# A change to a kernel

A Trainium2 kernel in Tile. Each change is traced through the code before it is run; then its result is given, and at the end why.

## The inputs

From the reference program:

~~~python
D_MODEL = 1024
BATCH = 1
SEQ = 512
DEPTH = 1
CHUNK = 64
QBLK = 128
A_QBLK = CHUNK
HEAD_DIM = 64
A_HEADS = 8
A_DIM = A_HEADS * HEAD_DIM
IDX_HEADS = 8
IDX_DIM = 64
TOPK_MAX = 256
B_HEADS = 8
B_DIM = B_HEADS * HEAD_DIM
C_HEADS = 4
C_HEAD_DIM = 128
C_DIM = C_HEADS * C_HEAD_DIM
N_MEM = 256
N_BRANCH = 3
D_FF = ((8 * D_MODEL // 3 + 255) // 256) * 256
REL_BUCKETS = 32
REL_MAX_DIST = 128
EPS = 1e-6
SPLIT_SIZES = (A_DIM, A_DIM, A_DIM, IDX_HEADS * IDX_DIM, IDX_DIM, IDX_HEADS,
               B_DIM, B_DIM, B_DIM, C_DIM, N_BRANCH * D_MODEL)
N_IN = sum(SPLIT_SIZES)
DEPTH_2 = 2
N_A = DEPTH_2 // 2
N_B = DEPTH_2 - N_A
PLE_DIM = 256
ROPE_THETA = 10000.0
A_HEADS_2 = 4
A_DQK = 128
A_DV = 256
A_QK = A_HEADS_2 * A_DQK
A_VW = A_HEADS_2 * A_DV
A_CONV = 4
A_CHUNK = 64
A_COLS = 2 * A_QK + 3 * A_VW + 2 * A_HEADS_2
B_KV_HEADS = 4
B_HD = 128
DILATED_GROUPS = ((128, 1), (512, 4), (2048, 16))
B_GROUPS = len(DILATED_GROUPS)
B_QW = B_GROUPS * B_KV_HEADS * B_HD
def setup_inputs(seed=0):
    out = dict(first_inputs(seed))
    for name, value in second_inputs(seed + 1).items():
        if name != "x":
            out[name + "_2"] = value
    return out
def setup_inputs(seed=0):
    import zlib
    import numpy as np
    out = dict(_drawn_inputs(seed))
    spreads = {}
    factors = {'b_gate': 8.0,
     'g_mem': 8.0,
     'g_mix_post': 3.319,
     'g_ffn_pre': 3.147,
     'g_ffn_post': 4.719,
     'hnorm_a_2': 3.598,
     'norm_kv_2': 8.0,
     'knorm_2': 8.0,
     'norm_b_2': 8.0,
     'qnorm_b_2': 8.0,
     'ple_norm_2': 7.307}
    for name, (base, spread) in spreads.items():
        noise = np.random.default_rng([zlib.crc32(name.encode()), seed]).standard_normal(out[name].shape)
        drawn = base * np.exp(spread * noise) if base else spread * noise
        out[name] = __import__('jax').numpy.asarray(drawn.astype(out[name].dtype))
    for name, factor in factors.items():
        out[name] = (out[name] * factor).astype(out[name].dtype)
    return out
~~~

## The kernel

This version passes the check below. Parts that the changes do not touch are left out, as marked.

~~~python
import math
from contextlib import ExitStack
import numpy as np
import concourse.bass as bass
import concourse.tile as tile
from concourse import mybir
from concourse import bass_isa
F32 = mybir.dt.float32
F32R = mybir.dt.float32r
BF = mybir.dt.bfloat16
AF = mybir.ActivationFunctionType
OP = mybir.AluOpType
PSUM = bass.MemoryType.PSUM
RMAX = bass_isa.ReduceOp.max
T = 512
# ... lines 16 to 28 left out
NV = _o
# ... lines 30 to 35 left out
def constants():
    p = np.arange(128)[:, None]
    c = np.arange(128)[None, :]
    m = {
        "ident": (p == c), "ones": np.ones((128, 128)),
        "stickneg": np.where(p >= c, NEG, 0.0),
        "chunkneg": np.where((c // 64) > (p // 64), NEG, 0.0),
        "causneg": np.where(p > c, NEG, 0.0),
    }
# ... lines 45 to 53 stand in the diff
    d3 = np.where((c - p >= 0) & ((c - p) % 4 == 0), 0.0, NEG)
    late = np.concatenate([cos2, sin2, d1, d2, d3], axis=1)
    return np.ascontiguousarray(cst, np.float32), np.ascontiguousarray(late, np.float32)
def rel_bucket(rel):
    nb, max_exact = 16, 8
    n = np.abs(rel)
    large = max_exact + (np.log(np.maximum(n, 1).astype(np.float32) / np.float32(max_exact))
# ... lines 61 to 68 left out
class K:
    def __init__(s, ctx, tc, A, dbg=None):
        s.ctx, s.tc, s.nc, s.A = ctx, tc, tc.nc, A
# ... lines 72 to 74 left out
        s.ready, s.share, s.pool_share, s.hi_dve = {}, 0.0, 0.0, False
        s.b4 = None
    def pool(s, name, bufs=1, space=None, ctx=None):
        kw = {"space": space} if space is not None else {}
        return (ctx or s.ctx).enter_context(s.tc.tile_pool(name=name, bufs=bufs, **kw))
# ... lines 80 to 92 left out
    def act(s, out, in_, func, **kw):
        i = s.nc.scalar.activation(out, in_, func, **kw)
        s.after(i, s.fence)
        s.since.append(i)
    def mm(s, out, l, r, start=False, stop=False):
        s.nc.tensor.matmul(out, l, r, start=start, stop=stop, skip_group_check=True)
    def mm3(s, out, l, r, start=False, stop=False):
        s.mm(out, l[0], r[0], start=start)
        s.mm(out, l[0], r[1])
        s.mm(out, l[1], r[0], stop=stop)
    def pre(s, *spec):
        nc = s.nc
        u = len(s.order)
        s.order.append(spec)
        raw = s.wraw.tile([128, 1024], F32, name="wraw")
        for c in ((0, 512), (512, 1024)) if u == 0 else ((0, 1024),):
            nc.sync.dma_start(raw[:, c[0]:c[1]], s.A["W"][u][:, c[0]:c[1]])
        hi = s.whp.tile([128, 1024], F32R, name="wh")
        lo = s.wlp.tile([128, 1024], F32R, name="wl")
# ... lines 112 to 117 stand in the diff
            nc.vector.tensor_copy(hi, raw)
        else:
            nc.scalar.activation(hi, raw, AF.Copy)
        s.share += s.pool_share
        if s.share >= 1.0:
            s.share -= 1.0
            nc.gpsimd.tensor_tensor(lo, raw, hi.bitcast(F32), op=OP.subtract)
        else:
            nc.vector.tensor_tensor(lo, raw, hi.bitcast(F32), op=OP.subtract)
        s.ready[spec] = hi, lo
    def w(s, *spec):
        if spec not in s.ready:
            s.pre(*spec)
        return s.ready.pop(spec)
    def blk(s, u, b, m=128):
        return (u[0][:, b * m:(b + 1) * m], u[1][:, b * m:(b + 1) * m])
    def fm_g(s, spec, xs, evac, n=T, m=128, cut=3, view=False):
        u = s.w(*spec)
        ps = s.dps.tile([128, T], F32, name="dps")
        po = ps.rearrange("p (i c) -> p i c", i=4) if view else ps[:m, :n]
        for k in range(8):
            s.mm3(po, s.blk(u, k, m), (xs[0][:, k, :n], xs[1][:, k, :n]), k == 0, k == 7)
            if k == cut:
                yield
        evac(ps)
        yield
    def fm(s, *args, **kw):
        for _ in s.fm_g(*args, **kw):
            pass
    def fm4_g(s, wname, c0s, xs, evac, ks=range(8), mid=None, banks=None, view=False):
        with ExitStack() as c:
            if banks:
                pt = banks()
                pss = [pt[:, T * i:T * i + T] for i in range(4)]
            else:
                pp = s.b4 or s.pool("fm4", 4, PSUM, ctx=c)
                pss = [pp.tile([128, T], F32, name="b4") for _ in range(4)]
# ... lines 155 to 165 left out
            s.drain(g)
            for m in range(4):
                evac(m, pss[m])
    def fm4(s, *args, **kw):
        s.drain(s.fm4_g(*args, **kw))
# ... lines 171 to 173 left out
        for n, _ in enumerate(g):
# ... lines 175 to 178 left out
    def weave(main, fill):
        for n in main:
            for _ in range(n):
                next(fill, None)
    @staticmethod
    def drain(g):
        for _ in g:
            pass
    def split(s, hi, lo, src, scale=None):
        nc = s.nc
        if scale is None:
            nc.scalar.activation(hi, src, AF.Copy)
            nc.vector.tensor_tensor(lo, src, hi.bitcast(F32), op=OP.subtract)
        else:
            nc.scalar.activation(hi, src, AF.Copy, scale=scale)
            nc.vector.scalar_tensor_tensor(lo, src, scale, hi.bitcast(F32), op0=OP.mult, op1=OP.subtract)
    def vec(s, name, i=0):
        return s.vecs[:, VEC[name] + i:VEC[name] + i + 1]
    def cst(s, name):
        return s.csts[:, CST[name]:CST[name] + 128]
    def silu(s, z, ps, bc, gain=None):
        nc = s.nc
        nc.vector.tensor_tensor(z, ps, bc, op=OP.mult)
        e = s.tmp.tile([128, T], F32, name="t512")
        s.act(e, z, AF.Exp, scale=-1.0)
        s.act(e, e, AF.Ln, bias=1.0)
        s.act(e, e, AF.Exp, scale=-1.0)
        if gain is None:
            nc.vector.tensor_tensor(z, z, e, op=OP.mult)
        else:
            nc.vector.scalar_tensor_tensor(z, z, gain, e, op0=OP.mult, op1=OP.mult)
    def ssq(s, src, n=T, eng=None):
        nc = s.nc
        with ExitStack() as c:
            sqp = s.pool("sq", 2, ctx=c)
            acc = None
            for j in range(4):
                sq = sqp.tile([128, 2, T], F32, name="sq")[:, :, :n]
# ... lines 217 to 221 left out
            S = s.tmp.tile([128, T], F32, name="t512")[:, :n]
# ... lines 223 to 227 left out
            S[0] = s.ssp.tile([128, T], F32, name="ss")
            nc.scalar.activation(S[0], src, AF.Square)
        else:
            t = s.tmp.tile([128, T], F32, name="t512")
            nc.scalar.activation(t, src, AF.Square)
            nc.vector.tensor_tensor(S[0], S[0], t, op=OP.add)
    def colsum(s, hi, lo, pool=None):
        ps = pool.tile([128, T], F32, name="ops") if pool else s.aps.tile([128, T], F32, name="aps")
        s.mm(ps, s.onesr, hi, start=True)
        s.mm(ps, s.onesr, lo, stop=True)
        return ps
    def rstd_g(s, S, n, D, bcp=None, cols=True):
        nc = s.nc
        nt = n // 128
        ps = s.aps.tile([128, T], F32, name="aps")
        bc = (bcp or s.bcp).tile([128, T], F32, name="bc")
# ... lines 244 to 253 left out
        cl = (bcp or s.bcp).tile([128, 4], F32, name="cols")
        nc.gpsimd.tensor_tensor(cl[:, :nt], v[:, :nt], s.mhalf[:, :nt], op=OP.pow)
        yield
        ps2 = s.aps.tile([128, T], F32, name="aps")
# ... lines 258 to 269 left out
    def xsplit(s, src, g, n=T, to=None, ks=range(8)):
        hi, lo = to or s.xs
        for k in ks:
            s.split(hi[:, k, :n], lo[:, k, :n], src[:, k, :n], s.vec(g, k))
        return hi, lo
# ... lines 275 to 284 left out
        nc, A = s.nc, s.A
        s.ctx.enter_context(s.tc.manual_schedule(engines={mybir.EngineType.PE}))
        s.const = s.pool("const")
        s.wraw = s.pool("wraw", 2)
# ... lines 289 to 292 left out
        s.tmp = s.pool("tmp", 4)
        s.small = s.pool("small", 4)
        s.bcp = s.pool("bc", 2)
        s.ssp = s.pool("ss", 1)
        s.dps = s.pool("dps", 3, PSUM)
        s.aps = s.pool("aps", 1, PSUM)
        dr = s.pool("scratch", 1, bass.MemoryType.DRAM)
        s.pw = [dr.tile([128, 8, T], F32, name="pw%d" % l) for l in range(2)]
        s.xs = (xsp.tile([128, 8, T], F32R, name="xh"), xsp.tile([128, 8, T], F32R, name="xl"))
# ... lines 302 to 306 left out
        s.epsc = s.const.tile([128, 1], F32, name="epsc")
# ... lines 308 to 313 left out
        z = s.tmp.tile([128, T], F32, name="t512")
        s.nc.vector.memset(z, 0.0)
        z = z.bitcast(BF)
        ps = s.aps.tile([128, T], F32, name="aps")
        for _ in range(n):
            s.mm(ps, z[:, 0:128], z[:, 0:T], True, True)
    def mixers(s):
        nc, A = s.nc, s.A
        with ExitStack() as ph:
# ... lines 323 to 336 left out
            nc.vector.tensor_copy(s.onesr, s.cst("ones"))
            nc.vector.tensor_copy(s.identb, s.cst("ident"))
# ... lines 339 to 362 left out
            S = [None]
# ... lines 364 to 368 left out
    def post_ev(s, r, S, m, ps, prev=None):
# ... lines 370 to 378 left out
        bc, _ = s.rstd_from(S[0], T, 1024, cols=False)
        s.S = [None]
        for k in range(8):
            t = s.tmp.tile([128, T], F32, name="t512")
# ... lines 383 to 399 left out
    def up(s, *args):
        s.drain(s.up_g(*args))
# ... lines 402 to 404 left out
        us, pss = {}, {}
        def prods(m, ks):
            if m // 2 not in us:
                us[m // 2] = s.w("rows", wname, m // 2)
            if m not in pss:
                pss[m] = s.dps.tile([128, T], F32, name="dps")
            for k in ks:
                s.mm3(pss[m], s.blk(us[m // 2], 4 * (m % 2) + k), (yh[:, k], yl[:, k]), k == 0, k == 3)
# ... lines 413 to 423 left out
                    t = s.tmp.tile([128, T], F32, name="t512")
# ... lines 425 to 429 left out
    def tokmajor_g(s, xs, wspecs, evac, ntt=4):
        with ExitStack() as c:
            pp = s.b4 or s.pool("vps", ntt, PSUM, ctx=c)
            pss = [pp.tile([128, T], F32, name="b4") for _ in range(ntt)]
# ... lines 434 to 444 left out
    def stack(s, S, src):
        nc = s.nc
        for hh in range(2):
            r, o = slice(64 * hh, 64 * hh + 64), slice(64 - 64 * hh, 128 - 64 * hh)
            nc.scalar.activation(S[hh][r], src[r], AF.Copy)
            nc.vector.tensor_tensor(S[hh][o], src[r], S[hh][r].bitcast(F32), op=OP.subtract)
# ... lines 451 to 457 left out
    def dsa_mem(s, x, iqc):
        nc, A = s.nc, s.A
# ... lines 460 to 463 left out
        with ExitStack() as br:
# ... lines 465 to 469 left out
                t = s.tmp.tile([128, T], F32, name="t512")[:, :n]
# ... lines 471 to 473 left out
            with ExitStack() as c:
# ... lines 475 to 477 left out
                def ev(m, ps):
                    q = wk.tile([128, T], F32, name="q")
                    nc.vector.tensor_tensor(q, ps, s.bc, op=OP.mult)
                    s.stack(iqs[2 * m:2 * m + 2], q)
                def mid():
                    yield
                    S = s.ssq(x, eng=nc.gpsimd)
                    yield
                    yield
                    s.bc, s.cols = yield from s.rstd_g(S, T, 1024)
# ... lines 488 to 493 left out
                def ev(ps):
                    k32 = wk.tile([128, T], F32, name="q")
                    nc.vector.tensor_tensor(k32[0:64], ps[0:64], s.bc[0:64], op=OP.mult)
                    nc.vector.tensor_tensor(k32[64:128], ps[0:64], s.bc[0:64], op=OP.mult)
                    s.split(ikh, ikl, k32)
                    nc.vector.scalar_tensor_tensor(iwT, ps[64:72], 8 ** -0.5, s.bc[64:72], op0=OP.mult, op1=OP.mult)
# ... lines 500 to 512 left out
                    def ev(t, ps):
                        s.split(mv[0][:, t], mv[1][:, t], ps, mstat["c"][:, t:t + 1])
                    def mid():
                        mstat["b"], mstat["c"] = yield from s.rstd_g(Sm, 256, 1024, bcp=mp)
# ... lines 517 to 523 left out
                    pt = s.aps.tile([128, T], F32, name="aps")
# ... lines 525 to 550 left out
                s.drain(fill)
# ... lines 552 to 554 left out
            G = s.gp.tile([128, 8, T], F32, name="G")
            with ExitStack() as c:
# ... lines 557 to 564 left out
                def logits(h):
                    z = wk.tile([128, 2, T], F32, name="z")
                    for m in range(2):
                        zp = zps.tile([128, T], F32, name="zps")
                        s.mm3(zp, [k[:, h, 128 * m:128 * m + 128] for k in mk], cq[h], True, True)
                        nc.scalar.activation(z[:, m], zp, AF.Copy)
                    mx = s.tmp.tile([128, T], F32, name="t512")
# ... lines 572 to 581 left out
                    S = [w1.tile([128, T], F32R, name="S%d" % i) for i in range(2)]
# ... lines 583 to 590 left out
                    rd = s.tmp.tile([128, T], F32, name="t512")
                    s.act(rd, dp, AF.Ln)
                    s.act(rd, rd, AF.Exp, scale=-1.0)
                    y = s.y32.tile([128, T], F32, name="y32")
# ... lines 595 to 597 left out
                def main():
                    for h in range(4):
                        logits(h)
                        yield 4 if h else 3
                        if h:
                            values(h - 1)
                    yield 4
                    values(3)
                    yield 1
# ... lines 607 to 612 left out
                s.drain(fill)
# ... lines 614 to 627 left out
        for lo, n, ii in ((0, 512, (0,)), (512, 512, (1, 3)), (1024, 256, (2,))):
            ps = s.aps.tile([128, T], F32, name="aps")
# ... lines 630 to 636 left out
    def stick_branch(s, br):
        nc = s.nc
        s.mark("stick")
        s.pool_share, s.hi_dve = 1.0, True
# ... lines 641 to 646 left out
        def ev(t, ps):
            p = ps.rearrange("p (h d) -> p h d", h=8)
            s.split(v[:, t, :, 0:64], v[:, t, :, 64:128], p, s.cols[:, t:t + 1])
        s.drain(s.tokmajor_g(s.xs, ("tm", "w_in", 3144), ev))
        s.gates_sigmoid(2, s.GC)
        pr = s.prp
        wk = s.pool("bw", 3, ctx=br)
        w1 = s.pool("bw1", 1, ctx=br)
        zpp = s.pool("zps", 1, PSUM, ctx=br)
        ops = s.pool("ops", 1, PSUM, ctx=br)
        pairs, st, ys = {}, {}, {}
        def proj(j):
            QS = [pr.tile([128, T], F32R, name="S%d" % i) for i in range(2)]
            KH = pr.tile([128, 2, T], F32R, name="H")
            KL = pr.tile([128, T], F32R, name="L")
            pairs[j] = QS, KH, KL
            def evq(ps):
                q = s.tmp.tile([128, T], F32, name="t512")
# ... lines 665 to 667 left out
                k = s.tmp.tile([128, T], F32, name="t512")
# ... lines 669 to 672 left out
        def logits(h):
            j, hh = divmod(h, 2)
            QS, KH, KL = pairs[j]
# ... lines 676 to 701 left out
                ps = pool.tile([128, T], F32, name=("aps" if pool is s.aps else "dps"))
# ... lines 703 to 717 left out
                ys[j] = s.y32.tile([128, T], F32, name="y32")
            r = slice(64 * hh, 64 * hh + 64)
            t = s.tmp.tile([128, T], F32, name="t512")
# ... lines 721 to 752 left out
        s.drain(proj(0))
        u = s.up_g("w_up_c", s.yC[0], s.yC[1], s.GC, True)
        m = s.mask_g()
        for _ in range(3):
# ... lines 757 to 761 left out
        s.drain(f)
# ... lines 763 to 769 left out
            q = s.tmp.tile([128, T], F32, name="t512")
# ... lines 771 to 773 left out
            k = s.tmp.tile([128, T], F32, name="t512")
# ... lines 775 to 778 left out
    def dsa_branch(s, br):
        nc, A = s.nc, s.A
        s.mark("dsa")
        s.pool_share, s.hi_dve = 0.5, False
# ... lines 783 to 788 left out
        def ev(t, ps):
            s.split(v[:, t, :, 0:64], vl[:, t], ps.rearrange("p (h d) -> p h d", h=8), s.cols[:, t:t + 1])
        s.drain(s.tokmajor_g(s.xs, ("tm", "w_in", 1024), ev))
        s.gates_sigmoid(1, s.GB)
        wk = s.pool("aw", 2, ctx=br)
        w1 = s.pool("aw1", 1, ctx=br)
        zpp = s.pool("zps", 1, PSUM, ctx=br)
        ops = s.pool("ops", 1, PSUM, ctx=br)
        st, ys = {}, {}
# ... lines 798 to 817 left out
            mx = s.tmp.tile([128, T], F32, name="t512")
# ... lines 819 to 844 left out
                ys[j] = s.y32.tile([128, T], F32, name="y32")
            rd = s.tmp.tile([128, T], F32, name="t512")
# ... lines 847 to 856 left out
        def main():
# ... lines 858 to 863 left out
            s.drain(f)
# ... lines 865 to 869 left out
        def fill():
            yield from s.dsa_proj(1)
            yield from u
            st["y"], st["G"] = s.ynew(), s.gp.tile([128, 8, T], F32, name="G")
            g = s.gates_g(0, st["G"])
            yield from s.dsa_proj(2)
            for _ in range(2):
                yield next(g)
            yield from s.dsa_proj(3)
            yield from g
        u = s.up_g("w_up_b", s.yB[0], s.yB[1], s.GB, False)
        for _ in range(3):
# ... lines 882 to 885 left out
        s.drain(f)
        s.drain(ua[0])
        s.pool_share = 0.0
    def ffn(s):
        nc = s.nc
        s.mark("ffn")
        xs = s.xs
        with ExitStack() as ph:
# ... lines 894 to 897 left out
            def mid():
                yield
                yield
                yield
                st["bc"] = (yield from s.rstd_g(s.S[0], T, 1024, cols=False))[0]
                s.table(SILU)
            r = rp.tile([128, 8, T], F32, name="r")
            S = [None]
            def gate(pg):
                g = wk.tile([128, T], F32, name="g")
                nc.vector.tensor_tensor(g, pg, st["bc"], op=OP.mult)
                s.act(g, g, AF.Silu)
                nc.gpsimd.tensor_tensor(g, g, st["bc"], op=OP.mult)
# ... lines 911 to 914 left out
                def act(i, g, pu):
                    f = wk.tile([128, T], F32, name="f")
                    nc.vector.tensor_tensor(f, pu, g, op=OP.mult)
                    s.split(fh[:, i], fl[:, i], f)
# ... lines 919 to 921 left out
                    def ev(m, ps):
                        if m < 2:
                            gs[m] = gate(ps)
                        else:
                            act(m - 2, gs[m - 2], ps)
# ... lines 927 to 936 left out
                    ps = s.dps.tile([128, T], F32, name="dps")
# ... lines 938 to 949 left out
    def mlstm(s):
        nc, A = s.nc, s.A
        s.mark("mlstm")
        xs = s.xs
        with ExitStack() as ph:
            qp = s.pool("mq", 1, ctx=ph)
            st = {}
            def mid():
                yield
                yield
                yield
                st["bc"], st["cols"] = yield from s.rstd_g(s.S[0], T, 1024)
                s.S = [None]
# ... lines 963 to 975 left out
                    nc.vector.tensor_tensor(c[:, 4:], ps, st["bc"], op=OP.mult)
# ... lines 977 to 1004 left out
                pt = s.aps.tile([128, T], F32, name="aps")
                for t in range(4):
                    nc.tensor.transpose(pt[:, 4 * t:4 * t + 4], u[:, 128 * t:128 * t + 128], s.cst("ident")[0:4, 0:4])
# ... lines 1008 to 1019 left out
            for g in range(2):
                s.drain(s.tokmajor_g(xs, ("tm2", "w_in_a_2", 1024 + 512 * g), lambda t, ps: s.split(
# ... lines 1022 to 1027 left out
            with ExitStack() as c2:
# ... lines 1029 to 1061 left out
                def values(h):
                    Eh, El, eb = hs[h]
                    sls = [slice(TOFF[i], TOFF[i] + TW[i]) for i in range(4)]
                    dn = s.aps.tile([128, T], F32, name="aps")
# ... lines 1066 to 1068 left out
                    d = s.tmp.tile([128, T], F32, name="t512")
                    nc.scalar.activation(d, dn, AF.Abs)
                    sq = []
                    for k in range(2):
                        nm = s.dps.tile([128, T], F32, name="dps")
# ... lines 1074 to 1078 left out
                        sq.append(s.tmp.tile([128, T], F32, name="t512"))
# ... lines 1080 to 1085 left out
                def norm(h):
                    sq, d = hs.pop(h)
                    S = s.aps.tile([128, T], F32, name="aps")
# ... lines 1089 to 1097 left out
                def main():
# ... lines 1099 to 1114 left out
                    s.drain(out)
                ys = [View(lambda k, t=t: t[:, :, 128 * k:128 * k + 128]) for t in (v, vl)]
                def ev(m, ps):
                    nc.vector.tensor_tensor(s.h[:, m], ps, s.h[:, m], op=OP.add)
                    s.ssq_add(s.S, s.h[:, m])
                def fill():
                    for m in range(8):
                        yield from s.fm_g(("fm2", "w_in_a_2", 3072 + 128 * m, 128), xs,
                                          lambda ps: s.silu(z[m], ps, bc, s.vec("hnorm", m)))
                out = s.fm4_g("w_out_a_2", [128 * m for m in range(4)], ys, ev, view=True,
                              banks=lambda: zpp.tile([128, 4 * T], F32, name="z"))
# ... lines 1126 to 1129 left out
    def ple_proj(s, l, between):
        nc, A = s.nc, s.A
        s.mark("plep")
        with ExitStack() as ph:
            pp = s.pool("plep", 1, ctx=ph)
            wk = s.pool("pleo", 2, ctx=ph)
            praw = pp.tile([128, 2, T], F32, name="praw")
            nc.sync.dma_start(praw, A["p"][l])
            ph_ = pp.tile([128, 2, T], F32R, name="ph")
# ... lines 1139 to 1144 left out
                    ps = s.dps.tile([128, T], F32, name="dps")
# ... lines 1146 to 1152 left out
    def ple(s, l):
        nc, A = s.nc, s.A
        s.mark("ple%d" % l)
        with ExitStack() as ph:
            pp = s.pool("ple", 1, ctx=ph)
            wk = s.pool("plew", 3, ctx=ph)
# ... lines 1159 to 1161 left out
            ks = range(8)
            s.xsplit(s.h, "ple_norm%d" % l, to=xs, ks=ks)
            st = {}
            def mid():
                yield
                yield
                st["bc"] = (yield from s.rstd_g(s.S[0], T, 1024, cols=False))[0]
                s.S = [None]
                s.table(SIGM)
            def ev(m, ps, c=slice(0, T)):
                g = wk.tile([128, T], F32, name="g")[:, c]
                nc.vector.tensor_tensor(g, ps[:, c], st["bc"][:, c], op=OP.mult)
                s.act(g, g, AF.Sigmoid)
# ... lines 1175 to 1180 stand in the diff
            s.fm4("w_ple_gate_2", [(l, 128 * m) for m in range(4)], xs, ev, ks=ks, mid=mid)
            for m in range(4, 7 if l else 8):
                s.fm(("pleg", l, m), xs, lambda ps: ev(m, ps))
            if l == 0:
                s.table(EXPLN)
            else:
                u = s.w("pleg", l, 7)
                ps = [s.dps.tile([128, T], F32, name="dps") for _ in range(2)]
                for i, c in enumerate((slice(0, 256), slice(256, T))):
                    for k in range(8):
                        s.mm3(ps[i][:, c], s.blk(u, k), (xs[0][:, k, c], xs[1][:, k, c]), k == 0, k == 7)
                    ev(7, ps[i], c)
        if s.dbg: s.dbg("h%d" % (2 + 2 * l), s.h)
    def dilated(s):
# ... lines 1195 to 1326 stand in the diff
                nc.vector.tensor_tensor(m4, m4, lw[:, :, :128], op=OP.max)
                nc.vector.tensor_tensor(m4[:, 1:], m4[:, 1:], lw[:, :3, 128:], op=OP.max)
                mb = wk.tile([128, T], F32, name="mb")
                nc.gpsimd.partition_all_reduce(mb, mx, 128, RMAX)
                b4 = mb.rearrange("p (i c) -> p i c", i=4)
                bp = mb.rearrange("p (a c) -> p c a", c=4)
                nc.vector.tensor_tensor(lw[:, :, :128], lw[:, :, :128], b4, op=OP.subtract)
                nc.vector.tensor_tensor(lw[:, :3, 128:], lw[:, :3, 128:], b4[:, 1:], op=OP.subtract)
                for g in range(2):
                    nc.vector.tensor_tensor(lc[:, :, g], lc[:, :, g], bp, op=OP.subtract)
# ... lines 1337 to 1353 stand in the diff
                    n = 256 if i < 3 else 128
                    s.mm(ot[:, 128 * i:128 * i + n], v[:, i, hsl], a[:, 256 * i:256 * i + n], i == 0, i == 3)
# ... lines 1356 to 1362 stand in the diff
                nc.vector.tensor_tensor(t, ot, t, op=OP.add)
                rd = s.tmp.tile([128, T], F32, name="t512")
# ... lines 1365 to 1396 stand in the diff
                    us[m // 2] = s.w("rows2", "w_out_b_2", m // 2)
                if m not in pss:
# ... lines 1399 to 1429 stand in the diff
        out[:] = a.transpose(1, 2, 0, 3).reshape(128, 1024)
    elif kind == "ffo":
        w = inp["w_ffn_out"][0]
        half, u = spec[1], spec[2]
        a = w[1408 * half:1408 * half + 1408].reshape(11, 128, 8, 128).transpose(2, 0, 1, 3).reshape(88, 128, 128)
        out[:] = a[8 * u:8 * u + 8].transpose(1, 0, 2).reshape(128, 1024)
    elif kind == "fm4":
        w, cs, ks = inp[spec[1]], spec[2], spec[3]
        w = w[0] if w.ndim == 3 and spec[1] != "w_ple_gate_2" else w
        for m, c0 in enumerate(cs):
# ... lines 1440 to 1453 left out
def host_arrays(inp, order):
    def cols(v, n):
        return np.asarray(v, np.float32).reshape(n, 128).T
    vec = np.zeros((128, NV), np.float32)
# ... lines 1458 to 1471 left out
    put("b_f", inp["b_gate_a_2"][0][4:, None])
    def fmaj(a, nk):
        return np.ascontiguousarray(a.T.reshape(nk, 128, a.shape[0]).transpose(1, 0, 2))
    p = np.arange(128)[:, None]
    c = np.arange(T)[None, :]
    relb = np.ascontiguousarray(inp["rel_bias"][rel_bucket(p - c)].transpose(2, 0, 1))
    W = np.zeros((N_UNITS, 128, 1024), np.float32)
# ... lines 1479 to 1488 stand in the diff
        k.run()
        assert len(k.order) <= N_UNITS
        return k.order
def kernel(**inputs):
    import concourse.bacc as _bacc
    import concourse.tile as _tile
    from concourse.bass_utils import run_bass_kernel_spmd as _run
    inp = {n: np.asarray(a) for n, a in inputs.items()}
    nc = _bacc.Bacc("TRN2", target_bir_lowering=False, num_devices=1)
    A = {n: nc.dram_tensor("in_" + n, sh, F32, kind="ExternalInput").ap() for n, sh in SHAPES.items()}
    A["out"] = nc.dram_tensor("out_0", (128, 8, T), F32, kind="ExternalOutput").ap()
# ... lines 1500 to 1505 left out
~~~

## The check

Each version is built for the chip and then run in the instruction-level simulator with its race detector on. The run must end, and the outputs must be finite and agree with the reference within bounds. A version can fail by a data race, a semaphore race, a deadlock, NaN or inf, wrong values, a read of memory that it has not written, or a refusal by the build. The simulator fills memory that was never written with NaN and refuses most reads of bytes that still belong to an earlier tile. Tile gives a tile its slot at its first write; tiles of one tag take their slots in the order in which the code first writes them, while other ready work may be reordered; a deadlock over slots is found when the kernel is built. The race detector takes semaphore waits and drains, with what follows from them, as order. Queue order serves between TensorE's matmuls and transposes, except in the row-tile case below; on another engine it does not order a compute instruction's write after an earlier compute instruction's read, whatever the distance. It also counts as data races, when nothing orders them, two engines on one PSUM bank and 32-partition quadrant, reads included; two matmuls from different row tiles of one tiling mode into one bank and quadrant; and two Pool instructions in which different Q7 cores both read or both write the same 16 partitions, the cores being counted from each operand's start partition. A wait on an engine's compute instruction covers its earlier compute instructions. Most reads of SBUF or PSUM bytes last written under another tensor's name are refused, padding included.

## Change 1, to the kernel above

~~~diff
--- before.py
+++ after.py
@@ -45,9 +45,9 @@
     cst = np.concatenate([np.asarray(m[n], np.float32) for n in CST], axis=1)
     inv = (10000.0 ** (-np.arange(0, 128, 2, dtype=np.float32) / np.float32(128))).astype(np.float32)
     ang = np.arange(T, dtype=np.float32)[:, None] * inv[None, :]
-    cos, sin = np.cos(ang).T, np.sin(ang).T
-    cos2 = np.concatenate([cos, cos], 0)
-    sin2 = np.concatenate([sin, -sin], 0)
+    cos, sin = np.cos(ang).reshape(128, 4, 64), np.sin(ang).reshape(128, 4, 64)
+    cos2 = np.concatenate([cos, cos], 2).reshape(128, 512)
+    sin2 = np.concatenate([-sin, sin], 2).reshape(128, 512)
     c2 = np.arange(256)[None, :]
     d1 = np.where((c2 - p >= 0) & (c2 - p <= 128), 0.0, NEG)
     d2 = np.where(c - p >= 0, 0.0, NEG)
@@ -112,6 +112,13 @@
         if u == 0:
             for c in (slice(0, 512), slice(512, 1024)):
                 s.split(hi[:, c], lo[:, c], raw[:, c])
+            s.ready[spec] = hi, lo
+            return
+        if spec[0] in ("quad", "fmg"):
+            n = 2 if spec[0] == "quad" else 8
+            for i in range(n):
+                c = slice(1024 // n * i, 1024 // n * (i + 1))
+                s.split(hi[:, c], lo[:, c], raw[:, c], s.vec(spec[-1], spec[3] * n + i))
             s.ready[spec] = hi, lo
             return
         if s.hi_dve:
@@ -1175,6 +1182,7 @@
                 nc.vector.tensor_tensor(g, g, pw[:, m, c], op=OP.mult)
                 nc.vector.tensor_tensor(s.h[:, m, c], s.h[:, m, c], g, op=OP.add)
                 if l == 0:
+                    s.split(s.xs[0][:, m], s.xs[1][:, m], s.h[:, m])
                     s.ssq_add(s.S, s.h[:, m])
                 else:
                     nc.sync.dma_start(A["out"][:, m, c], s.h[:, m, c])
@@ -1195,132 +1203,153 @@
         nc, A = s.nc, s.A
         s.mark("dil")
         xs = s.xs
-        s.pool_share = 0.5
+        s.pool_share = 0.0
         with ExitStack() as ph:
             kp = s.pool("dk", 1, ctx=ph)
             late = kp.tile([128, 1536], F32, name="late")
             nc.sync.dma_start(late, A["late"])
             cs = late[:, :1024]
             d1, d23 = late[:, 1024:1280], late[:, 1280:1536]
+            ck = kp.tile([128, 1024], F32, name="ck")
             kT = kp.tile([128, 4, T], F32, name="kT")
             kTp = kp.tile([128, 4, T], F32, name="kTp")
             v = kp.tile([128, 4, T], F32, name="v")
             vq = kp.tile([128, 4, T], F32, name="vq")
             zsb = kp.tile([128, 4, T], F32, name="zs")
-            y32 = kp.tile([128, 4, T], F32, name="y32")
-            st = {}
-            todo = []
-            def rope(ps, cs, dst, dstp, x, pool):
-                nc.vector.tensor_tensor(x, ps, st["bc"], op=OP.mult)
-                sq = s.tmp.tile([128, T], F32, name="t512")
-                sqh = pool.tile([128, T], F32R, name="sqh")
-                sql = pool.tile([128, T], F32R, name="sql")
-                nc.scalar.activation(sq, x, AF.Square)
-                nc.scalar.activation(sqh, x, AF.Square)
-                nc.vector.tensor_tensor(sql, sq, sqh.bitcast(F32), op=OP.subtract)
-                t1 = s.tmp.tile([128, T], F32, name="t512")
-                t2 = s.tmp.tile([128, T], F32, name="t512")
-                nc.gpsimd.tensor_tensor(t1, x, cs[:, :T], op=OP.mult)
-                nc.vector.tensor_tensor(t2[0:64], x[64:128], cs[64:128, T:], op=OP.mult)
-                nc.vector.tensor_tensor(t2[64:128], x[0:64], cs[0:64, T:], op=OP.mult)
-                nc.gpsimd.tensor_tensor(x, t1, t2, op=OP.add)
-                def rest():
-                    a = s.colsum(sqh, sql)
-                    r = s.tmp.tile([128, T], F32, name="t512")
-                    s.act(r, a, AF.Ln, scale=1.0 / 128, bias=s.epsc)
-                    s.act(r, r, AF.Exp, scale=-0.5)
-                    if dstp is not None:
-                        nc.vector.tensor_tensor(dstp, x.rearrange("p (a c) -> p c a", c=4),
-                                                r.rearrange("p (a c) -> p c a", c=4), op=OP.mult)
-                    if dst is not None:
-                        nc.gpsimd.tensor_tensor(dst, x, r, op=OP.mult)
-                todo.append(rest)
-            def flush(n=99):
-                while todo and n:
-                    todo.pop(0)()
-                    n -= 1
-            s.xsplit(s.h, "norm_kv")
-            def mid():
-                yield
-                st["bc"], st["cols"] = yield from s.rstd_g(s.S[0], T, 1024)
-                s.S = [None]
-            with ExitStack() as c:
-                kq = s.pool("kq", 4, ctx=c)
-                s.b4 = s.pool("b4", 4, PSUM, ctx=c)
-                ck = s.pool("ck", 1, ctx=c).tile([128, 1024], F32, name="ck")
-                nc.scalar.activation(ck, cs, AF.Copy, scale=s.vec("knorm"))
-                nc.scalar.activation(cs, cs, AF.Copy, scale=s.vec("qnorm"))
-                s.fm4("w_kv_2", [128 * h for h in range(4)], xs, lambda h, ps: rope(
-                    ps, ck, kT[:, h], kTp[:, h].rearrange("p (c a) -> p c a", c=4), kT[:, h], kq), mid=mid)
-                n = 0
-                for _ in s.tokmajor_g(xs, ("tm2", "w_kv_2", 512), lambda t, ps: nc.scalar.activation(
-                        v[:, t], ps, AF.Copy, scale=st["cols"][:, t:t + 1])):
-                    n += 1
-                    if n >= 4:
-                        flush(1)
-            s.b4 = None
-            bc = st["bc"]
+            y32 = kT
             wk = s.pool("dw", 1, ctx=ph)
             w2 = s.pool("dw2", 2, ctx=ph)
-            s.pool_share = 1.0
-            for t in range(4):
+            q3 = s.pool("dq", 3, ctx=ph)
+            xp = s.pool("dx", 5, ctx=ph)
+            s.b4 = s.pool("b4", 4, PSUM, ctx=ph)
+            rg = s.tmp.tile([128, T], F32, name="t512")
+            nc.sync.dma_start(rg, A["rg"])
+            for i, t in ((0, ck), (1, cs)):
+                nc.vector.tensor_tensor(
+                    t.rearrange("p (w c f) -> p w c f", w=2, c=4), cs.rearrange("p (w c f) -> p w c f", w=2, c=4),
+                    rg[:, 256 * i:256 * i + 256].rearrange("p (w f) -> p w f", w=2).unsqueeze(2).to_broadcast([128, 2, 4, 128]),
+                    op=OP.mult)
+            cols = kp.tile([128, 8], F32, name="cl8")
+            col2 = kp.tile([128, 4], F32, name="cl2")
+            bc = s.bcp.tile([128, T], F32, name="bc")
+            def rstd_g():
+                S = s.S[0]
+                s.S = [None]
+                ps = s.aps.tile([128, T], F32, name="aps")
+                for t in range(4):
+                    s.mm(ps[:, t:t + 1], S[:, 128 * t:128 * t + 128], s.cst("ones")[:, 0:1], True, True)
+                    s.mm(ps[:, 4 + t:5 + t], S[:, t:T:4], s.cst("ones")[:, 0:1], True, True)
+                m = s.small.tile([128, 8], F32, name="rv8")
+                nc.scalar.activation(m, ps[:, :8], AF.Copy)
+                s.act(cols, m, AF.Ln, scale=1.0 / 1024, bias=s.epsc)
+                s.act(cols, cols, AF.Exp, scale=-0.5)
+                nc.vector.tensor_tensor(col2, cols[:, 4:], cols[:, 4:], op=OP.mult)
+                yield
+                ps2 = s.aps.tile([128, T], F32, name="aps")
+                for t in range(4):
+                    nc.tensor.transpose(ps2[:, 128 * t:128 * t + 128],
+                                        cols[:, t:t + 1].to_broadcast([128, 128]), s.cst("ident"))
+                nc.vector.tensor_copy(bc, ps2)
+                yield
+            def quad(wname, c0s, gain, hooks, classes=True):
+                pss = [s.b4.tile([128, T], F32, name="b4") for _ in range(4)]
+                for k in range(8):
+                    if k % 2 == 0:
+                        u = s.w("quad", wname, tuple(c0s), k // 2, gain)
+                    c = slice(512 * (k % 2), 512 * (k % 2) + 512)
+                    for t in range(4):
+                        r = slice(t, T, 4) if classes else slice(128 * t, 128 * t + 128)
+                        s.mm3(pss[t], (xs[0][:, k, r], xs[1][:, k, r]), (u[0][:, c], u[1][:, c]), k == 0, k == 7)
+                    for f in hooks.get(k, ()):
+                        f()
+                return pss
+            def rope(pss, tab):
+                ss = w2.tile([128, 4, 4], F32, name="rss")
+                X = []
                 for c in range(4):
-                    nc.sync.dma_start(vq[32 * t:32 * t + 32, c, :], v[c:128:4, t, :])
-            s.xsplit(s.h, "norm_b")
+                    x = xp.tile([128, 4, 128], F32, name="rx")
+                    nc.scalar.activation(x, pss[c].rearrange("p (j f) -> p j f", j=4), AF.Copy)
+                    X.append(x)
+                for c in range(4):
+                    x = X[c]
+                    for j in range(4):
+                        sq = w2.tile([128, 128], F32, name="rsq")
+                        nc.scalar.activation(sq, x[:, j], AF.Square, accum_out=ss[:, c, j:j + 1])
+                    t1 = s.tmp.tile([128, T], F32, name="t512")
+                    t2 = s.tmp.tile([128, T], F32, name="t512")
+                    nc.vector.tensor_tensor(
+                        t1.rearrange("p (j f) -> p j f", j=4), x,
+                        tab[:, 128 * c:128 * c + 128].unsqueeze(1).to_broadcast([128, 4, 128]), op=OP.mult)
+                    t2v = t2.rearrange("p (j h f) -> p j h f", j=4, h=2)
+                    xv = x.rearrange("p j (h f) -> p j h f", h=2)
+                    for i in range(2):
+                        nc.vector.tensor_tensor(
+                            t2v[:, :, i], xv[:, :, 1 - i],
+                            tab[:, 512 + 128 * c + 64 * i:576 + 128 * c + 64 * i].unsqueeze(1).to_broadcast([128, 4, 64]),
+                            op=OP.mult)
+                    nc.vector.tensor_tensor(x.rearrange("p j f -> p (j f)"), t1, t2, op=OP.add)
+                f = w2.tile([128, 4, 4], F32, name="rf")
+                nc.vector.tensor_tensor(f, ss, col2.unsqueeze(2).to_broadcast([128, 4, 4]), op=OP.mult)
+                s.act(f, f, AF.Ln, scale=1.0 / 128, bias=s.epsc)
+                s.act(f, f, AF.Exp, scale=-0.5)
+                nc.vector.tensor_tensor(f, f, cols[:, 4:].unsqueeze(2).to_broadcast([128, 4, 4]), op=OP.mult)
+                for c in range(4):
+                    nc.vector.tensor_tensor(X[c], X[c], f[:, c].unsqueeze(2).to_broadcast([128, 4, 128]), op=OP.mult)
+                return X
+            def turned(X, j):
+                ps = s.dps.tile([128, T], F32, name="dps")
+                for c in range(4):
+                    nc.tensor.transpose(ps[:, 128 * c:128 * c + 128], X[c][:, j], s.cst("ident"))
+                return ps
+            def keys():
+                for h in range(4):
+                    ps = turned(XK, h)
+                    nc.scalar.activation(kTp[:, h], ps, AF.Copy)
+                    nc.vector.tensor_copy(kT[:, h].rearrange("p (a c) -> p c a", c=4),
+                                          ps.rearrange("p (c a) -> p c a", c=4))
             qt = {}
-            def qev(h, g, ps):
-                x = w2.tile([128, T], F32, name="rx")
-                if g == 0:
-                    qt[h] = (w2.tile([128, T], F32, name="q1"), w2.tile([128, 4, 2, 128], F32, name="q23"))
-                    rope(ps, cs, qt[h][0], None, x, w2)
-                else:
-                    rope(ps, cs, None, qt[h][1][:, :, g - 1, :], x, w2)
-            def q_g(h, g):
-                n = 0
-                for _ in s.fm_g(("fm2", "w_in_b_2", 512 * g + 128 * h, 128), xs, lambda ps: qev(h, g, ps), cut=3):
-                    n += 1
-                    if n == 2 and len(todo) > 1:
-                        flush(1)
-                    yield
-            def z_g(m):
-                n = 0
-                for _ in s.fm_g(("fm2", "w_in_b_2", 1536 + 128 * m, 128), xs, lambda ps: s.silu(zsb[:, m], ps, bc), cut=3):
-                    n += 1
-                    if n == 1:
-                        flush(1)
-                    yield
-            def fill():
-                for h in range(1, 4):
-                    for g in range(3):
-                        yield from q_g(h, g)
-                for m in range(4):
-                    yield from z_g(m)
-            for g in range(3):
-                s.drain(q_g(0, g))
-            zpp = s.pool("zps", 1, PSUM, ctx=ph)
+            def queries(X, tiles):
+                for j, (h, g) in enumerate(tiles):
+                    if g == 0:
+                        qt[h] = q3.tile([128, T], F32, name="q1"), q3.tile([128, 4, 2, 128], F32, name="q23")
+                    ps = turned(X, j).rearrange("p (c a) -> p c a", c=4)
+                    if g == 0:
+                        nc.vector.tensor_copy(qt[h][0].rearrange("p (a c) -> p c a", c=4), ps)
+                    else:
+                        nc.scalar.activation(qt[h][1][:, :, g - 1, :], ps, AF.Copy)
+            QS = [[(h, g) for h in range(4) for g in range(3)][4 * i:4 * i + 4] for i in range(3)]
+            def qquad(i, hooks):
+                return rope(quad("w_in_b_2", [512 * g + 128 * h for h, g in QS[i]], "norm_b", hooks), cs)
+            def z_tile(m):
+                u = s.w("fmg", "w_in_b_2", 1536 + 128 * m, 0, "norm_b")
+                ps = s.dps.tile([128, T], F32, name="dps")
+                for k in range(8):
+                    s.mm3(ps, s.blk(u, k), (xs[0][:, k], xs[1][:, k]), k == 0, k == 7)
+                s.silu(zsb[:, m], ps, bc)
             sc = 128 ** -0.5
             hs = {}
             def logits(h):
                 q1, q23 = qt[h]
-                zt = zpp.tile([128, 4 * T], F32, name="z")
+                l = w2.tile([128, 4 * T], F32, name="l")
+                zb = [s.b4.tile([128, T], F32, name="b4") for _ in range(4)]
                 for i in range(4):
                     n = 256 if i < 3 else 128
-                    s.mm(zt[:, 256 * i:256 * i + n], kT[:, h, 128 * i:128 * i + 128], q1[:, 128 * i:128 * i + n],
-                         start=i in (0, 2), stop=True)
+                    s.mm(zb[i // 2][:, 256 * (i % 2):256 * (i % 2) + n], kT[:, h, 128 * i:128 * i + 128],
+                         q1[:, 128 * i:128 * i + n], start=i in (0, 2), stop=True)
                 for c in range(4):
-                    s.mm(zt[:, 1024 + 256 * c:1280 + 256 * c], kTp[:, h, 128 * c:128 * c + 128],
+                    s.mm(zb[2 + c // 2][:, 256 * (c % 2):256 * (c % 2) + 256], kTp[:, h, 128 * c:128 * c + 128],
                          q23[:, c].rearrange("p g a -> p (g a)"), start=c in (0, 2), stop=True)
-                l = w2.tile([128, 4 * T], F32, name="l")
                 lw = l[:, :1024].rearrange("p (i c) -> p i c", i=4)
                 lc = l[:, 1024:].rearrange("p (c g a) -> p c g a", c=4, g=2)
-                zw = zt[:, :1024].rearrange("p (i c) -> p i c", i=4)
-                nc.vector.scalar_tensor_tensor(lw[:, :3], zw[:, :3], sc, d1.unsqueeze(1).to_broadcast([128, 3, 256]),
-                                               op0=OP.mult, op1=OP.add)
-                nc.vector.scalar_tensor_tensor(lw[:, 3, :128], zw[:, 3, :128], sc, d1[:, :128],
-                                               op0=OP.mult, op1=OP.add)
-                nc.vector.scalar_tensor_tensor(l[:, 1024:].rearrange("p (c n) -> p c n", c=4),
-                                               zt[:, 1024:].rearrange("p (c n) -> p c n", c=4), sc,
-                                               d23.unsqueeze(1).to_broadcast([128, 4, 256]), op0=OP.mult, op1=OP.add)
+                def masked(o, z, d, n, m):
+                    nc.vector.scalar_tensor_tensor(
+                        l[:, o:o + n * m].rearrange("p (i c) -> p i c", i=n), z[:, :n * m].rearrange("p (i c) -> p i c", i=n),
+                        sc, d[:, :m].unsqueeze(1).to_broadcast([128, n, m]), op0=OP.mult, op1=OP.add)
+                masked(0, zb[0], d1, 2, 256)
+                masked(512, zb[1], d1, 1, 256)
+                masked(768, zb[1][:, 256:], d1, 1, 128)
+                masked(1024, zb[2], d23, 2, 256)
+                masked(1536, zb[3], d23, 2, 256)
                 mx = wk.tile([128, T], F32, name="mx")
                 nc.vector.tensor_tensor(mx.rearrange("p (a c) -> p c a", c=4), lc[:, :, 0], lc[:, :, 1], op=OP.max)
                 m4 = mx.rearrange("p (i c) -> p i c", i=4)
@@ -1337,17 +1366,15 @@
                 s.act(l[:, :896], l[:, :896], AF.Exp)
                 s.act(l[:, 1024:], l[:, 1024:], AF.Exp)
                 a23 = wk.tile([128, T], F32, name="a23")
-                nc.gpsimd.tensor_tensor(a23.rearrange("p (c a) -> p c a", c=4), lc[:, :, 0], lc[:, :, 1], op=OP.add)
+                nc.vector.tensor_tensor(a23.rearrange("p (c a) -> p c a", c=4), lc[:, :, 0], lc[:, :, 1], op=OP.add)
                 ws = wk.tile([128, T], F32, name="ws")
                 w4 = ws.rearrange("p (i c) -> p i c", i=4)
                 nc.vector.tensor_tensor(ws.rearrange("p (i b c) -> p i b c", i=4, c=4), a23.rearrange("p (c i b) -> p i b c", c=4, i=4),
                                         lw[:, :, :128].rearrange("p i (b c) -> p i b c", c=4), op=OP.add)
-                nc.gpsimd.tensor_tensor(w4[:, 1:], w4[:, 1:], lw[:, :3, 128:], op=OP.add)
-                S = [wk.tile([128, T], F32R, name="S%d" % i) for i in range(2)]
-                s.split(S[0], S[1], ws)
-                hs[h] = l, a23, S
+                nc.vector.tensor_tensor(w4[:, 1:], w4[:, 1:], lw[:, :3, 128:], op=OP.add)
+                hs[h] = l, a23, ws
             def values(h):
-                a, a23, S = hs.pop(h)
+                a, a23, ws = hs.pop(h)
                 ot = s.dps.tile([128, T], F32, name="dps")
                 hsl = slice(128 * h, 128 * h + 128)
                 for i in range(4):
@@ -1356,7 +1383,8 @@
                 oc = s.dps.tile([128, T], F32, name="dps")
                 for c in range(4):
                     s.mm(oc[:, 128 * c:128 * c + 128], vq[:, c, hsl], a23[:, 128 * c:128 * c + 128], c == 0, c == 3)
-                dn = s.colsum(S[0], S[1])
+                dn = s.aps.tile([128, T], F32, name="aps")
+                s.mm(dn, s.cst("ones"), ws, True, True)
                 t = s.tmp.tile([128, T], F32, name="t512")
                 nc.scalar.activation(t.rearrange("p (a c) -> p c a", c=4),
                                      oc.rearrange("p (c a) -> p c a", c=4), AF.Copy)
@@ -1365,32 +1393,12 @@
                 s.act(rd, dn, AF.Ln)
                 s.act(rd, rd, AF.Exp, scale=-1.0)
                 nc.vector.tensor_tensor(y32[:, h], t, rd, op=OP.mult)
-            def main():
-                yield 4
-                for h in range(4):
-                    logits(h)
-                    yield 3
-                    if h:
-                        values(h - 1)
-                    if h < 3:
-                        yield 3
-                yield 99
-                for h in range(3):
-                    finish(h)
-                next(out)
-                next(out)
-                next(out)
-                values(3)
             def finish(h):
                 nc.vector.tensor_tensor(y32[:, h], y32[:, h], zsb[:, h], op=OP.mult)
                 s.split(xs[0][:, h], xs[1][:, h], y32[:, h])
             def ev(m, ps):
                 nc.vector.tensor_tensor(s.h[:, m], ps, s.h[:, m], op=OP.add)
                 s.ssq_add(s.S, s.h[:, m])
-            out = s.fm4_g("w_out_b_2", [128 * m for m in range(4)], xs, ev, ks=range(4), banks=lambda: zpp.tile(
-                [128, 4 * T], F32, name="z"))
-            s.weave(main(), fill())
-            s.pool_share = 0.0
             us, pss = {}, {}
             def prods(m, ks):
                 if m // 2 not in us:
@@ -1399,31 +1407,67 @@
                     pss[m] = s.dps.tile([128, T], F32, name="dps") if m < 7 else s.aps.tile([128, T], F32, name="aps")
                 for k in ks:
                     s.mm3(pss[m], s.blk(us[m // 2], 4 * (m % 2) + k), (xs[0][:, k], xs[1][:, k]), k == 0, k == 3)
-            for m in (4, 5, 6):
+            r = rstd_g()
+            pk = quad("w_kv_2", [128 * h for h in range(4)], "norm_kv", {2: [lambda: next(r)], 4: [lambda: next(r)]})
+            XK = rope(pk, ck)
+            X0 = qquad(0, {5: [keys]})
+            X1 = qquad(1, {5: [lambda: queries(X0, QS[0])]})
+            logits(0)
+            z_tile(0)
+            pv = quad("w_kv_2", [512 + 128 * h for h in range(4)], "norm_kv", {5: [lambda: queries(X1, QS[1])]}, False)
+            for t in range(4):
+                nc.scalar.activation(v[:, t], pv[t], AF.Copy, scale=cols[:, t:t + 1])
+                for c in range(4):
+                    nc.sync.dma_start(vq[32 * t:32 * t + 32, c, :], v[c:128:4, t, :])
+            logits(1)
+            z_tile(1)
+            X2 = qquad(2, {4: [lambda: values(0)]})
+            z_tile(2)
+            values(1)
+            z_tile(3)
+            for h in range(2):
+                finish(h)
+            queries(X2, QS[2])
+            logits(2)
+            out = s.fm4_g("w_out_b_2", [128 * m for m in range(4)], xs, ev, ks=range(4))
+            prods(4, range(2))
+            logits(3)
+            next(out)
+            next(out)
+            values(2)
+            finish(2)
+            next(out)
+            values(3)
+            finish(3)
+            prods(4, (2,))
+            for m in (5, 6, 7):
                 prods(m, range(3))
-            finish(3)
             s.drain(out)
-            for m in (4, 5, 6):
+            for m in (4, 5, 6, 7):
                 prods(m, (3,))
                 ev(m, pss[m])
-            prods(7, range(4))
-            ev(7, pss[7])
+            s.b4 = None
             s.pool_share = 1.0
         if s.dbg: s.dbg("h3", s.h)
 def unit_array(inp, spec):
     kind = spec[0]
     out = np.zeros((128, 1024), np.float32)
-    if kind in ("fm", "fm2", "pleg"):
+    if kind in ("fm", "fm2", "pleg", "fmg"):
         if kind == "pleg":
             w, c0, m = inp["w_ple_gate_2"][spec[1]], 128 * spec[2], 128
         else:
-            w, c0, m = inp[spec[1]], spec[2], spec[3]
+            w, c0, m = inp[spec[1]], spec[2], 128 if kind == "fmg" else spec[3]
             w = w[0] if w.ndim == 3 else w
         out[:, :8 * m] = w[:, c0:c0 + m].reshape(8, 128, m).transpose(1, 0, 2).reshape(128, 8 * m)
     elif kind in ("tm", "tm2"):
         w, c0, kk = inp[spec[1]], spec[2], spec[3]
         w = w[0] if w.ndim == 3 else w
         out[:] = w[256 * kk:256 * kk + 256, c0:c0 + 512].reshape(2, 128, 512).transpose(1, 0, 2).reshape(128, 1024)
+    elif kind == "quad":
+        w, cs, kk = inp[spec[1]], spec[2], spec[3]
+        w = w[0] if w.ndim == 3 else w
+        for i, c0 in enumerate(cs):
+            out.reshape(128, 2, 4, 128)[:, :, i] = w[256 * kk:256 * kk + 256, c0:c0 + 128].reshape(2, 128, 128).transpose(1, 0, 2)
     elif kind in ("rows", "rows2"):
         w, j = inp[spec[1]][0], spec[2]
         a = w[:, 256 * j:256 * j + 256].reshape(4, 128, 2, 128)
@@ -1479,10 +1523,12 @@
     for i, spec in enumerate(order):
         W[i] = unit_array(inp, spec)
     cst, late = constants()
+    rg = np.concatenate([np.concatenate([g, np.roll(g, 64)]) for g in (inp["knorm_2"].reshape(-1), inp["qnorm_b_2"].reshape(-1))])
+    rg = np.ascontiguousarray(np.broadcast_to(rg, (128, 512)), np.float32)
     return {"W": W, "x": fmaj(inp["x"][0], 8), "mem": fmaj(inp["mem"][0], 8), "vec": vec, "cst": cst, "late": late,
-            "relb": relb, "p": np.stack([fmaj(inp["p_2"][l][0], 2) for l in range(2)])}
+            "relb": relb, "rg": rg, "p": np.stack([fmaj(inp["p_2"][l][0], 2) for l in range(2)])}
 SHAPES = {"W": (N_UNITS, 128, 1024), "x": (128, 8, T), "mem": (128, 8, 256), "vec": (128, NV), "cst": (128, NCST),
-          "late": (128, 1536), "relb": (8, 128, T), "p": (2, 128, 2, T)}
+          "late": (128, 1536), "rg": (128, 512), "relb": (8, 128, T), "p": (2, 128, 2, T)}
 def emit(tc, A, dbg=None):
     with ExitStack() as ctx:
         k = K(ctx, tc, A, dbg)
~~~

### Trace

1. The diff, in order.
- `constants()`: `cos2`, `sin2` become token-major [128, 4·128]; `late` keeps 1536 columns.
- `pre`: units `quad` and `fmg` are split with a gain from `s.vec`.
- `ple`, l == 0: a `split` of `s.h[:, m]` into `s.xs`.
- `dilated`: `ck` moves into `kp`; new `cl8`, `cl2`, `rg`; pools `dq` (3), `dx` (5) and `b4` (4 PSUM, now for the whole phase) replace `kq` and `zps`; `y32 = kT`; new `rstd_g`, `quad`, `turned`, `keys`, `queries`, `z_tile`, and `rope` is rewritten.
- `logits`/`values`: four `b4` tiles in place of `z`; `ws` in fp32 replaces `S0`, `S1`; two adds move from Pool to VectorE.
- The tail is reordered. `unit_array` gains `quad`, `fmg`; `SHAPES` gains `rg`.

2. Tables. `ang` has row t; `.reshape(128, 4, 64)` puts token 4p+c at [p, c]. `quad` uses `r = slice(t, T, 4)`, so row a of `pss[t]` is token 4a+t, and `rope` multiplies it by `tab[:, 128*c:...]`. These agree. The first half needs x0·cos − x1·sin: `t2v[:, :, 0]` is `xv[:, :, 1]` times −sin. The sine multiplies the opposite half, so its gain must be rolled by 64: `rg` is [g, roll g] twice, 512 columns. `ck` (i=0) reads `cs` before i=1 overwrites `cs` in place. Each pattern has partition plus three free dims, as in the retained `ws.rearrange("p (i b c) -> p i b c"...)`. Values agree.

3. Weights. `quad` spec is (kind, name, columns, k//2, gain): `spec[3] * 2 + i` gives gain column k, and slice i of 512 is row block k. `unit_array` fills `[128, 2, 4, 128]` from rows 256kk. `fmg` has `spec[3]` = 0, n = 8, 128 columns each; `m` is 128. Gain sits on the contracted partition, so folding it into W instead of x is equal. Does the unit count pass `N_UNITS`? Old: 4+4+12+4+2+2 = 28. New: 4+12+4+4+2+2 = 28. It is unchanged.

4. `s.xs` written inside `ple`. Could a later `fm(("pleg", l, m), xs, ...)` read the overwritten blocks? That holds only if the local `xs` is `s.xs`; its assignment is in the left-out lines 1159 to 1161. The printed call is `s.xsplit(..., to=xs, ks=ks)`, whereas the old `dilated`, with `xs = s.xs`, called `s.xsplit(s.h, "norm_kv")` without `to`. This points to a separate buffer but does not prove it. In `ev` with l == 0, `c` is the whole range, so all eight m fill all of `s.xs` before `dilated` reads them.

5. Norms. `next(r)` at k=2 fills columns 0–3 (natural tokens) and 4–7 (`S[:, t:T:4]`, classes). Each is one `start` matmul on its own column; the Trainium skill's PSUM page says `first_mm` clears bits and not data, so earlier columns survive. `col2` is the class rstd squared. `f` = (mean(x²)·rstd² + eps)^−½ · rstd, the old result with x left unscaled. Both `next(r)` calls precede `rope(pk, ck)`, so `cols` and `col2` are written. `bc` comes at k=4, from natural `cols[:, t]`, which suits `z_tile`. `S` is taken before `s.S = [None]`. All sixteen entries of `ss` are written by `accum_out`.

6. Layouts. `turned` gives columns (c a); `kTp` keeps that, and `kT` writes it through `(a c) -> p c a`, token 4a+c. `q1` is natural, `q23[:, :, g-1, :]` class order. `QS` = (0,0)(0,1)(0,2)(1,0) / (1,1)(1,2)(2,0)(2,1) / (2,2)(3,0)(3,1)(3,2). `logits(0)` follows set 0, `logits(1)` follows set 1 (hook in `pv`), `logits(2)` and `logits(3)` follow set 2. `q1` and `q23` have three slots; head 3 takes head 0's after `logits(0)`. No operand is missing.

7. PSUM: dps 3 + aps 1 + b4 4 = 8 banks. `logits`: i=0,1 fill `zb[0]`, i=2,3 fill `zb[1]` (i=3 at 256 to 383), c pairs fill `zb[2]`, `zb[3]`. `start` falls only on the first in each bank; the second finds its bits clear and overwrites disjoint columns. `masked(768, zb[1][:, 256:], d1, 1, 128)` reads just the written 128. Columns 896–1023 of `l` stay unwritten, and the readers `l[:, :896]`, `lw[:, :3, 128:]` and a 128-wide i=3 avoid them.

8. Slots of `rx`: five, four per `rope`. XK dies in `keys` at k=5 of quad 0, before X0 is first written; X0 dies in the hook of quad 1; X1 dies in that of `pv`, before X2. `b4` is released by four copies at the head of `rope`, or by the five `masked` calls, or by the `v` copies. Every next set has its releases earlier in code.

9. `a23` and `ws` have one slot, yet `logits(1)` precedes `values(0)`. Does `a23(1)` wait in a cycle? It needs the matmuls of `values(0)`, which on TensorE follow `logits(1)`, `z_tile(1)` and five trips of quad 2. Those need `b4` (the masked reads, before `a23(1)`, with `l` in two slots), dps (`silu`) and weights. None reads `a23(1)`, and other ready work may go ahead of it. `t512` order is `z_tile(1)`, `values(0)`, then X2's `rope`; `logits` prints none. No cycle forms. The same check for `logits(3)` before `values(2)`: the next `b4` users are `out`'s tiles, freed by `masked`, not by `a23(3)`.

10. `y32 = kT`: `values(h)` writes `kT[:, h]`, last read by `logits(h)`, which precedes it; other heads use other columns. The bytes keep the name `kT`.

11. Tail. `finish(0)`, `finish(1)` overwrite `xs` blocks after `z_tile(3)`, the last reader of split h. `prods(4, range(2))` needs heads 0 and 1. Do two `next(out)` stay within k=0,1? The body is partly left out, but the old code took three before `finish(3)`, with four k in all, which fits one k per step. Dps: `pss[4]` plus `ot`, `oc` is 3; later 4, 5, 6 in dps and 7 in aps after `dn`. Live weights peak at the second `out` unit, `us[2]`, `us[3]`, three as before.

12. SBUF in `dilated`, bytes per partition. Old: 55296 + 12288 + 40960 = 108544. New: kp 51264, dw 8192, dw2 17664, dq 18432, dx 10240, `rv8` 128: 105920. It shrinks; only `rv8`'s 128 bytes last outside this phase.

13. Legality and order. Pool no longer touches these adds and never PSUM. Both engines reading one dps bank in `keys` are ordered by Tile's bank tracking. VectorE inputs all start at partition 0. `vq`'s DMAs read `v[:, t]` after its copy through tracked tiles. `dn` uses fp32 `ones` and `ws`, both complete.

14. Weighing. No printed line gives a failure. The riskiest new access is the `s.xs` write in `ple`, closed only as far as `to=xs` shows a separate operand; if it were shared, values would be wrong. Next is the early `next(out)`. The forecast is a pass.

Verdict before the run: it passes the check (chance of passing: 82 in 100).

### Result

The version passed the check.

## Why change 1 passed

A near version deadlocked:

~~~text
DeadlockException: Deadlock detected!
Tile wh_11427 (needed by I-11429, InstActivation from kernel.py::127) is waiting for a slot of tag 'wh' (without tag= or offset=, a tile's tag is its name) of pool 'wh' (bufs=3); all of that tag's slots are held by wh_11150, wh_11261, wh_11307.
Tile wraw_11485 (needed by I-11486, InstDMACopy from kernel.py::109) is waiting for a slot of tag 'wraw' (without tag= or offset=, a tile's tag is its name) of pool 'wraw' (bufs=2); all of that tag's slots are held by wraw_11425, wraw_11455.
[cut]
~~~

From that version to this one:

~~~diff
--- before.py
+++ after.py
@@ -1422,6 +1422,7 @@
             logits(1)
             z_tile(1)
-            X2 = qquad(2, {2: [lambda: values(0)], 6: [lambda: values(1)]})
+            X2 = qquad(2, {4: [lambda: values(0)]})
             z_tile(2)
+            values(1)
             z_tile(3)
             for h in range(2):
@@ -1430,6 +1431,5 @@
             logits(2)
             out = s.fm4_g("w_out_b_2", [128 * m for m in range(4)], xs, ev, ks=range(4))
-            for m in (4, 5):
-                prods(m, range(2))
+            prods(4, range(2))
             logits(3)
             next(out)
@@ -1440,7 +1440,6 @@
             values(3)
             finish(3)
-            for m in (4, 5):
-                prods(m, (2,))
-            for m in (6, 7):
+            prods(4, (2,))
+            for m in (5, 6, 7):
                 prods(m, range(3))
             s.drain(out)
~~~

The tightest place is the `dps` tag, which has three slots: `s.pool("dps", 3, PSUM)`. Each `values(h)` needs two at once, because `ot` is freed by `nc.vector.tensor_tensor(t, ot, t, op=OP.add)`, which waits for the copy of `oc` into `t`. Before `values(2)` the passing version opens only one tail product, `prods(4, range(2))`. So `pss[4]`, `ot` and `oc` make three.

The near version opened `pss[4]` and `pss[5]` there. With `ot` that fills the tag, and `oc` is a fourth tile. `pss[4]` and `pss[5]` are freed only by `ev`, after `k = 2` and `k = 3`. Block 2 needs `finish(2)`, hence `values(2)` itself. That is a cycle of slot waits and data, and reordering other ready work does not open it, because tiles of one tag are first written in code order.

The printed message names `wh` and `wraw`, not `dps`, and is cut. The waiting `InstActivation` is likely the `hi` copy of a later weight unit, queued behind the stalled TensorE stream. Which units hold the three `wh` slots cannot be fixed, since part of `fm4_g` is left out.

The moved `values(1)` opens no tail product, and nothing printed ties it to the deadlock. The deciding rule, that a tile waits until a slot of its tag is free, is in the message; the count comes from the code.

On a chip. No chip run of this version is shown, and a pass in the simulator leaves that open.

The trace in hindsight. The forecast was right. Step 11 decided it: "`pss[4]` plus `ot`, `oc` is 3" recounts to the three `dps` slots exactly. It does not say that one more open product closes a cycle, and step 14 ranked the `s.xs` write in `ple` above it.

The 28 units before and after in step 3, the eight banks in step 7 and the sums 108544 and 105920 in step 12 recount as written.

Step 4 rested on left-out lines for the local `xs`, and step 11 on the left-out body of `fm4_g` for the early `next(out)`. The pass settles both doubts for the simulator.

To carry over. When accumulations are opened early in a tail like this one, count the tiles of their PSUM tag still open at each later routine that needs several at once, and check whether closing them needs that routine's own result.
